# A change to a kernel

A Trainium2 kernel in Tile. Each change is traced through the code before it is run; then its result is given, and at the end why.

## The inputs

From the reference program:

~~~python
D_MODEL = 1024
BATCH = 1
SEQ = 512
DEPTH = 1
D_FF = 2816
D_PLE = 256
D_GMLP = D_MODEL
N_SGU_GROUPS = 4
CHUNK = 128
D_POOL = D_MODEL
POOL_WINDOWS = (2, 4, 8, 16)
N_POOL_GROUPS = len(POOL_WINDOWS)
D_IN = 2 * D_GMLP + D_POOL + 2 * D_MODEL
EPS = 1e-6
PLE_DIM = 256
D_MIX = D_MODEL
HEAD_DIM = 64
RMS_EPS = 1e-6
CONV_W = D_MIX // 4
CONV_K = 3
NSA_HEADS = 6
NSA_KV_HEADS = 2
NSA_GROUP = NSA_HEADS // NSA_KV_HEADS
NSA_W = NSA_HEADS * HEAD_DIM
NSA_KV_W = NSA_KV_HEADS * HEAD_DIM
CMP_BLOCK = 32
CMP_STRIDE = 16
SLC_BLOCK = 64
SLC_TOPK = 16
WIN = 512
Q_BLOCK = 128
FORCE_SCORE = 1e4
DIL_PAIRS = ((128, 1), (512, 4), (2048, 16))
DIL_HEADS_PER_PAIR = 2
DIL_HEADS = DIL_HEADS_PER_PAIR * len(DIL_PAIRS)
DIL_W = DIL_HEADS * HEAD_DIM
DIL_BLOCK = 128
IN_SIZES = ((CONV_W,) * 4
            + (NSA_W,) + (NSA_KV_W,) * 6
            + (NSA_HEADS * 3, NSA_W)
            + (DIL_W,) * 4)
D_IN_2 = sum(IN_SIZES)
_drawn_inputs = setup_inputs
def setup_inputs(seed=0):
    out = dict(first_inputs(seed))
    for name, value in second_inputs(seed + 1).items():
        if name != "x":
            out[name + "_2"] = value
    return out
def setup_inputs(seed=0):
    import zlib
    import numpy as np
    out = dict(_drawn_inputs(seed))
    spreads = {}
    factors = {'ffn1_pre_g': 4.346,
     'ffn1_post_g': 6.114,
     'mix_pre_g': 3.965,
     'sgu_norm_g': 23.774,
     'sgu_b': 8.0,
     'pool_scale': 6.094,
     'mix_post_g': 4.649,
     'ffn2_pre_g': 7.28,
     'ffn2_post_g': 8.0,
     'ple_pre_g': 8.0,
     'ple_post_g': 5.193,
     'norm_mix_2': 3.697,
     'conv_b_2': 34.098,
     'cmp_pe_2': 3.257,
     'p_2': 4.297,
     'w_ple_gate_2': 6.116,
     'w_ple_proj_2': 4.275}
    for name, (base, spread) in spreads.items():
        noise = np.random.default_rng([zlib.crc32(name.encode()), seed]).standard_normal(out[name].shape)
        drawn = base * np.exp(spread * noise) if base else spread * noise
        out[name] = __import__('jax').numpy.asarray(drawn.astype(out[name].dtype))
    for name, factor in factors.items():
        out[name] = (out[name] * factor).astype(out[name].dtype)
    return out
~~~

## The kernel

This version passes the check below. Parts that the changes do not touch are left out, as marked.

~~~python
import contextlib
from contextlib import ExitStack
import concourse.bass as bass
import concourse.tile as tile
from concourse import mybir
from concourse.masks import make_identity
from concourse._compat import with_exitstack
F32 = mybir.dt.float32
F32R = mybir.dt.float32r
I32 = mybir.dt.int32
AF = mybir.ActivationFunctionType
OP = mybir.AluOpType
AX = mybir.AxisListType
P = 128
T = 512
D = 1024
DK = D // P
FF = 2816
FK = FF // P
EPS = 1e-6
NEG = -1e30
HALVES = ((0, 256), (256, 512))
ALL = ((0, 512),)
G_FFN1_PRE, G_FFN1_POST, G_MIX_PRE, G_SGU, G_POOL, G_MIX_POST = 0, 8, 16, 24, 32, 40
# ... lines 25 to 29 left out
class Weights:
    def __init__(self, nc, pool, ahead, bufs, raw_bufs, act):
        self.nc, self.pool, self.ahead, self.bufs, self.raw_bufs = nc, pool, ahead, bufs, raw_bufs
# ... lines 33 to 35 left out
    def add(self, pieces, nk, ncols, units):
        r = len(self.specs)
        self.specs.append((pieces, nk, ncols))
        for u in units or [None]:
            self.plan.append((r, u))
# ... lines 41 to 100 left out
    def ensure(self, n):
        while self.made < min(self.used + n, len(self.plan)):
            self._make()
    def fill(self, n):
        while (self.made < min(self.used + n, len(self.plan))
               and self.plan[self.made][1] is not None):
            self._make()
    def next(self, fill=True):
        self.ensure(1)
        n = self.used
        self.used += 1
        if fill:
            self.fill(self.ahead)
        return self.ready.pop(n)
@with_exitstack
def kernel_body(ctx: ExitStack, tc: tile.TileContext, a: dict, out: bass.AP):
# ... lines 117 to 119 left out
    cp = ctx.enter_context(tc.tile_pool(name="consts", bufs=1))
# ... lines 121 to 124 left out
    pp = ctx.enter_context(tc.tile_pool(name="psum", bufs=8, space=bass.MemoryType.PSUM))
    uid = [0]
    def nm(s):
        uid[0] += 1
        return f"{s}_{uid[0]}"
    def act(dt=F32):
        return ap_.tile([P, T], dt, tag="a", name=nm("a"))
    def tmp(dt=F32):
        return tp.tile([P, T], dt, tag="t", name=nm("t"))
    def small(n, dt=F32):
        w = 16 if n <= 16 else 96
        return sp.tile([P, w], dt, tag=f"s{w}", name=nm("s"), bufs=24 if w == 16 else 4)[:, :n]
    def psum():
        return pp.tile([P, 512], F32, tag="ps", name=nm("ps"))
    W = Weights(nc, wp, 3, 4, 2, act)
    def add_ffn(g, u, d, f0):
# ... lines 141 to 143 left out
        for m in range(0, D, 256):
# ... lines 145 to 147 left out
    def w2(c0, n, **kw):
        W.block(w2in, 0, 8, c0, n, **kw)
# ... lines 150 to 153 left out
    cols(a["w_in"], 3 * D, 3 * D + 512, True)
    for c in range(2):
        for k0 in (0, 4):
            src = a["w_in"][k0 * P:(k0 + 4) * P, D + 512 * c:D + 512 * c + 512]
            W.add([(0, src.rearrange("(k p) c -> p k c", p=P))], 4, 512,
                  [(0, 2, 0, 512), (2, 4, 0, 512)])
    cols(a["w_in"], 3 * D + 512, 4 * D)
    cols(a["w_in"], 0, D)
    cols(a["w_in"], 2 * D, 2 * D + 512)
    cols(a["w_out_a"], 0, D)
    cols(a["w_in"], 2 * D + 512, 3 * D)
    cols(a["w_in"], 4 * D, 4 * D + 512)
    W.block(a["pool_w"].rearrange("g k c -> (g k) c"), 0, 8, 0, 256)
    cols(a["w_in"], 4 * D + 512, 4 * D + 768)
    cols(a["w_out_b"], 0, 512)
    cols(a["w_in"], 4 * D + 768, 5 * D)
    cols(a["w_out_b"], 512, D)
    cols(a["w_o"], 0, D)
    add_ffn("ffn2_w_gate", "ffn2_w_up", "ffn2_w_down", 0)
    cols(a["ple_w_gate"], 0, 512, True)
    W.block(a["ple_w_proj"], 0, 2, 0, D, 512)
    cols(a["ple_w_gate"], 512, D)
    w2(C_KC, 256, act=True)
    W.add([(0, w2in[:, C_KS:C_KS + 128].rearrange("(k p) c -> p k c", p=P)),
# ... lines 178 to 180 left out
    for k0, nk, units in ((0, 6, ((0, 3), (3, 6))), (6, 2, ((0, 2),))):
        rows = w2in[k0 * P:(k0 + nk) * P]
        W.add([(0, rows[:, C_VS:C_VS + 128].rearrange("(k p) c -> p k c", p=P)),
# ... lines 184 to 192 left out
    for k0 in (0, 4):
        rows = w2in[k0 * P:(k0 + 4) * P]
        W.add([(0, rows[:, C_DV:C_DV + 384].rearrange("(k p) c -> p k c", p=P))],
# ... lines 196 to 198 left out
    W.block(a["w_ple_proj_2"], 0, 2, 0, D, 512)
    cols(a["w_out_2"], 0, 512, True)
    cols(a["w_out_2"], 512, D)
    for c in (0, 512):
        for k0 in (0, 4):
            rows = a["w_ple_gate_2"][k0 * P:(k0 + 4) * P, c:c + 512]
            W.add([(0, rows.rearrange("(k p) c -> p k c", p=P))], 4, 512,
                  None if c == 0 else [(0, 2, 0, 512), (2, 4, 0, 512)])
    g0row = tmp()[0:8, :P]
# ... lines 208 to 221 left out
    ident = cp.tile([P, P], F32, name="ident")
    make_identity(nc, ident)
    ones = cp.tile([P, 1], F32, name="ones")
    nc.vector.memset(ones, 1.0)
    mhalf = cp.tile([P, 4], F32, name="mhalf")
    nc.vector.memset(mhalf, -0.5)
    nc.scalar.activation(tmp()[:, :1], ones, AF.Copy)
    grow = tmp()[0:96, :P]
    for i, n in enumerate(("ffn1_pre_g", "ffn1_post_g", "mix_pre_g", "sgu_norm_g", "pool_scale",
                           "mix_post_g", "ffn2_pre_g", "ffn2_post_g", "ple_pre_g", "ple_post_g",
                           "norm_mix_2")):
        nc.gpsimd.dma_start(grow[8 * i:8 * i + 8, :], a[n].rearrange("(r c) -> r c", c=P))
    nc.gpsimd.dma_start(grow[88:94, :], a["conv_w_2"].rearrange("k (r c) -> (k r) c", c=P))
    nc.gpsimd.dma_start(grow[94:96, :], a["conv_b_2"].rearrange("(r c) -> r c", c=P))
    pads = [cp.tile([P, 16 + T], F32, name=f"pad{i}") for i in range(3)]
    for p in pads:
# ... lines 238 to 244 stand in the diff
        nc.scalar.activation(hi, src, AF.Copy, scale=gc)
        nc.vector.scalar_tensor_tensor(lo, src, gc, hi.bitcast(F32), op0=OP.mult, op1=OP.subtract)
    split = lambda src, hi, lo: W.split(hi, lo, src)
    def pair():
        return act(F32R), act(F32R)
    def power(col):
        nc.gpsimd.tensor_tensor(col, col, mhalf[:, :col.shape[1]], op=OP.pow)
    def col_to_row(col):
        ps = psum()
        for i in range(col.shape[1]):
            nc.tensor.transpose(ps[:, i * P:(i + 1) * P], col[:, i:i + 1].to_broadcast([P, P]), ident)
        return ps[:, :col.shape[1] * P]
    def mm_k(ps, parts, v, first, last, c0=0, t0=0, t1=T):
# ... lines 258 to 261 left out
    def mm(ps, unit, xs, k0, first, last, c0=0, t0=0, t1=T):
        nk = len(unit)
        for k in range(nk):
            mm_k(ps, unit[k], xs[k0 + k], first and k == 0, last and k == nk - 1, c0, t0, t1)
# ... lines 266 to 272 left out
                                 stop=last and k == nk - 1 and j == 2)
    def unit_mm(xs):
        ps = S.slot if S.slot is not None else psum()
        S.slot = None
        side, S.side = S.side, []
        u = W.next(S.fill)
        for k in range(DK):
            mm_k(ps, u[k], xs[k], k == 0, k == DK - 1)
            for job in side[len(side) * k // DK:len(side) * (k + 1) // DK]:
# ... lines 282 to 294 stand in the diff
            self.acc = act()
            self.row = act()
            self.seen = set()
            self.late = []
            self.col = [None] * 4
        def add(self, src, hf, eng, late=False):
            t0, t1 = HALVES[hf] if hf is not None else (0, T)
            new = {0, 1} if hf is None else {hf}
            if not new & self.seen:
                self.seen |= new
                nc.scalar.activation(self.acc[:, t0:t1], src, AF.Square)
            else:
                sq, acc = tmp()[:, :t1 - t0], self.acc[:, t0:t1]
                nc.scalar.activation(sq, src, AF.Square)
                self.late.append(lambda: eng.tensor_tensor(acc, acc, sq, op=OP.add))
                if not late:
                    self.flush()
        def flush(self):
            while self.late:
                self.late.pop(0)()
        def column(self, hf):
            ps = psum()
            for i in range(2):
                t = (2 * hf + i) * P
                nc.tensor.matmul(ps[:, i:i + 1], self.acc[:, t:t + P], ones, start=True, stop=True)
            c = small(2)
            nc.vector.tensor_scalar(c, ps[:, :2], 1.0 / D, EPS, op0=OP.mult, op1=OP.add)
            power(c)
            self.c = c
            for i in range(2):
                self.col[2 * hf + i] = c[:, i:i + 1]
# ... lines 326 to 331 stand in the diff
    S.slot, S.fill, S.side = None, True, []
    warm = psum()
    def warm_up(n):
        for _ in range(n):
            nc.tensor.transpose(warm[:, :P], ident, ident)
    warm_up(8)
    pg = psum()
    nc.tensor.transpose(pg[:, :8], g0row, ident[:8, :8])
    nc.vector.tensor_copy(G0, pg[:, :8])
    xs = [pair() for _ in range(DK)]
    units0 = [[], []]
    S.open = [psum() for _ in range(4)]
    def open_k(k, units, pss, xs, t0=0, t1=T, hf=0):
        for u in range(4):
            mm_k(pss[u][:, t0:t1], units[u // 2][k], xs[k], k == 0, k == DK - 1, (u % 2) * P, t0, t1)
    norm0 = Norm()
    prev = None
    for k in range(DK + 1):
        if k < DK:
# ... lines 351 to 356 left out
                for j in range(2):
                    units0[j] += W.split_act([raw0[j][q]])
        if k == 1:
            warm_up(4)
        if k:
            nc.scalar.activation(h[k - 1], prev, AF.Copy)
            norm0.add(h[k - 1], None, nc.vector)
            if k < DK:
                open_k(k - 1, units0, S.open, xs)
# ... lines 366 to 381 stand in the diff
            p()
        tail_evac(0)
        fnorm.flush()
        nn = Norm()
        xs = [None] * DK
# ... lines 387 to 411 stand in the diff
        fnorm.column(0)
        hook("column")
        W.ensure(2)
        b[2 + w0]()
        fnorm.to_row(0)
        hook("row")
        for p in b[3 + w0:]:
# ... lines 419 to 455 stand in the diff
        def gate_evac(ps):
            s = tmp()
            nc.vector.tensor_tensor(s, ps, row, op=OP.mult)
            nc.scalar.activation(s, s, AF.Silu)
            nc.gpsimd.tensor_tensor(s, s, row, op=OP.mult)
            return s
        def up_evac(ps, s):
            nc.vector.tensor_tensor(s, ps, s, op=OP.mult)
            hid.append(pair())
# ... lines 465 to 485 stand in the diff
            pss = [psum(), psum()]
            for k0 in (0, 8, 16):
# ... lines 488 to 495 stand in the diff
            u = W.next()
            for hf, (t0, t1) in enumerate(HALVES):
                mm(pss[hf][j], u, hid, 0, True, False, t0=t0, t1=t1)
        us = [W.next(False) for _ in range(4)]
        if extra is not None:
            W.load_act(2, 2)
        def part(x, hf, k):
            t0, t1 = HALVES[hf]
# ... lines 504 to 514 stand in the diff
    def staged(stages, items, extra=None, flush=None):
        for step in range(len(items) + len(stages) - 1):
            if flush is not None:
                flush()
            for j, stage in reversed(list(enumerate(stages))):
                if 0 <= step - j < len(items):
                    stage(*items[step - j])
            if extra and step in extra:
                extra[step]()
    def last_units(n, src, evac):
        us = [W.next(False) for _ in range(n)]
        pss = [[psum()[:, t0:t1] for _ in range(n)] for t0, t1 in HALVES]
        def part(j, hf, k):
            t0, t1 = HALVES[hf]
            mm(pss[hf][j], us[j][k:k + 4], src, k, k == 0, k == 4, t0=t0, t1=t1)
        def tail_evac(hf):
            staged(evac, [(8 - n + j, pss[hf][j], hf) for j in range(n)])
        return [[lambda j=j, hf=hf, k=k: part(j, hf, k) for j in range(n) for k in (0, 4)]
                for hf in range(2)], tail_evac
    def mixer():
        xs, row = S.xs, S.row
# ... lines 536 to 538 left out
        nc.gpsimd.affine_select(ws_raw, ws_raw, pattern=[[0, 4], [-1, P]], base=0,
                                channel_multiplier=1, compare_op=OP.is_ge, fill=0.0)
        nc.gpsimd.dma_start(bbc, bass.AP(tensor=a["sgu_b"].tensor, offset=a["sgu_b"].offset,
                                         ap=[[0, P], [1, T]]))
        icnt = small(16)
# ... lines 544 to 546 left out
        def sig(ps):
            s = act()
            nc.vector.tensor_tensor(s, ps, row, op=OP.mult)
            nc.scalar.activation(s, s, AF.Sigmoid)
            return s
        vn = [[act(), act()] for _ in range(4)]
        norm = S.norm
        def v_evac(t, c, ps):
            nc.scalar.activation(vn[t][c], ps, AF.Gelu_apprx_tanh, scale=norm.col[t])
        us = [W.next(False), W.next(False)]
        W.ensure(2)
        us += [W.next(False), W.next(False)]
        for t in range(4):
# ... lines 560 to 570 stand in the diff
        pss = [psum() for _ in range(4)]
        for q in range(4):
            u = W.next()
            for t in range(4):
                mm_tok(pss[t], u, xs, 2 * q, t, q == 0, q == 3)
        for t in range(4):
            v_evac(t, 1, pss[t])
        for m in range(4):
            sga.append(sig(unit_mm(xs)))
        ps = psum()
        for g in range(4):
            nc.tensor.transpose(ps[:, g * P:(g + 1) * P], ws_raw[:, g * P:(g + 1) * P], ident)
        nc.scalar.activation(wsT, ps, AF.Copy)
        for i in range(4):
            st = small(12)
            for c in range(2):
                nc.vector.bn_stats(st[:, 6 * c:6 * c + 6], vn[i][c])
            mv = small(2)
            nc.vector.bn_aggr(mv, st.rearrange("p (c s) -> p c s", c=2))
            r = small(1)
            nc.vector.tensor_scalar(r, mv[:, 1:2], EPS, None, op0=OP.add)
            power(r)
# ... lines 593 to 596 left out
        def gated(m, u):
# ... lines 598 to 603 left out
            s = tmp()
            nc.vector.scalar_tensor_tensor(
                s.rearrange("p (c t) -> p c t", c=4), pv.rearrange("p (c t) -> p c t", c=4),
                gcol(G_SGU, m), bbc[:, None, g * P:(g + 1) * P].to_broadcast([P, 4, P]),
                op0=OP.mult, op1=OP.add)
# ... lines 609 to 611 left out
        us = []
        def u_evac(ps):
            u = act()
            nc.vector.tensor_tensor(u, ps, row, op=OP.mult)
            nc.scalar.activation(u, u, AF.Gelu_apprx_tanh)
            us.append(u)
        diff = [None] * DK
        def pool_evac(m, ps):
            w = 2 << (m // 2)
            cpad = pads[m % 3]
            nc.vector.tensor_tensor(cpad[:, 16:], ps, row, op=OP.mult)
            cur = cpad
            others = [q for q in pads if q is not cpad]
            step = 1
            while step < w:
                nxt = others[0] if cur is not others[0] else others[1]
                (nc.gpsimd if step > 1 else nc.vector).tensor_tensor(
                    nxt[:, 16:], cur[:, 16:], cur[:, 16 - step:16 - step + T], op=OP.add)
                cur = nxt
                step *= 2
            return m, w, cpad, cur
        def pool_diff(m, w, cpad, cur):
            d = tmp()
# ... lines 635 to 641 left out
        for m in range(DK):
            u_evac(unit_mm(xs))
            if m >= 2:
                gated(m - 2, us[m - 2])
        sums = []
        for m in range(4):
            ps = unit_mm(xs)
            if m < 2:
                gated(6 + m, us[6 + m])
            if m:
                pool_diff(*sums.pop())
            sums.append(pool_evac(m, ps))
        ya = []
        for m in range(DK):
            ps = unit_mm(av)
            nc.vector.tensor_tensor(sga[m], ps, sga[m], op=OP.mult)
            ya.append(sga[m])
            if m == 0:
                pool_diff(*sums.pop())
        sgb = []
        for m in range(4, DK):
            ps = unit_mm(xs)
            if m > 4:
                pool_diff(*sums.pop())
            sums.append(pool_evac(m, ps))
        for m in range(4):
            sgb.append(sig(unit_mm(xs)))
            if m == 0:
                pool_diff(*sums.pop())
        bs = [None] * DK
        for j in range(2):
            u = W.next()
            for g in range(4):
                ps = psum()
                mm(ps, u[2 * g:2 * g + 2], diff, 2 * g, True, True)
                m = 2 * g + j
                bs[m] = pair()
                split_gain(ps, gcol(G_POOL, m), *bs[m])
        y = []
        for q in range(2):
            sgb += [sig(unit_mm(xs)) for _ in range(2)]
            for j in range(4):
                m = 4 * q + j
                ps = unit_mm(bs)
                nc.vector.tensor_tensor(sgb[m], ps, sgb[m], op=OP.mult)
# ... lines 687 to 704 stand in the diff
        for i in range(2):
            nc.gpsimd.dma_start(raw[i].rearrange("p (i c) -> p i c", i=2),
                                src[i * 256:(i + 1) * 256].rearrange("(i p) c -> p i c", p=P))
        return raw
    def split_p(raw):
        res = []
        for k in range(2):
            ps = psum()
            for i in range(4):
                o = (i % 2) * 256 + k * P
                nc.tensor.transpose(ps[:, i * P:(i + 1) * P], raw[i // 2][:, o:o + P], ident)
            res.append(pair())
            split(ps, *res[-1])
        return res
    def ple():
        xs, row = S.xs, S.row
        ps_ = S.p
        e = []
        def proj(u, j):
            ps = psum()
# ... lines 725 to 737 stand in the diff
            t0, t1 = HALVES[hf] if hf is not None else (0, T)
            live[m] = tmp()[:, :t1 - t0]
            nc.vector.tensor_tensor(live[m], ps, row[:, t0:t1], op=OP.mult)
        def sigmoid(m, ps, hf):
# ... lines 742 to 773 stand in the diff
        pss = [[psum()[:, t0:t1] for _ in range(4)] for t0, t1 in HALVES]
        def part(j, hf, k):
            t0, t1 = HALVES[hf]
            mm(pss[hf][j], us[j][k:k + 4], xs, k, k == 0, k == 4, t0=t0, t1=t1)
        def tail_evac(hf):
            staged(stages, [(4 + j, pss[hf][j], hf) for j in range(4)])
        def st(j, *which):
# ... lines 781 to 790 stand in the diff
        def F(n=1):
            for _ in range(n):
                rest()
                if fill:
                    fill.pop(0)()
        def rest():
            for job in [late.pop(0) for _ in range(len(late))]:
                job()
        def scaled(ps, func=None):
            t = act()
            nc.vector.tensor_tensor(t, ps, row, op=OP.mult)
            if func is not None:
                nc.scalar.activation(t, t, func)
            return t
        def feat(func=None):
            return scaled(unit_mm(xs), func)
# ... lines 807 to 811 left out
        def masked(ps, i, n0, n1, mask, mx, dst):
            nc.vector.tensor_tensor_reduce(dst, ps[:, :n1 - n0], mask, op0=OP.add, op1=OP.min,
                                           scale=-0.125, scalar=3e38, accum_out=mx[:, i:i + 1])
        def causal_scores(passes, mask):
            t = [act() for _ in range(3)]
            ss = [t[0][:, 384:512], t[1][:, 0:256], t[0][:, 0:384], t[2]]
            mx = small(4)
            p01 = psum()
            pss = [p01[:, 0:256], p01[:, 256:512], psum(), psum()]
            for i in range(4):
                score(pss[i], passes, i, 0, (i + 1) * P)
            for i in range(4):
                masked(pss[i], i, 0, (i + 1) * P, mask[:, 384 - i * P:], mx, ss[i])
            return ss, mx
        def exps(ss, mx):
            den = small(4)
            for i in range(4):
                nc.scalar.activation(ss[i], ss[i], AF.Exp, bias=mx[:, i:i + 1], scale=-1.0,
# ... lines 830 to 834 left out
        def transposes(ss):
            pts = [psum() for _ in range(3)]
# ... lines 837 to 860 left out
        def join(t, po, e):
            dst, oth = slice(64 * e, 64 * e + 64), slice(64 - 64 * e, 128 - 64 * e)
            nc.scalar.activation(t[dst, :], po[oth, :], AF.Copy)
            nc.vector.tensor_tensor(t[dst, :], po[dst, :], t[dst, :], op=OP.add)
        def gated(t, z, eng=nc.vector):
            eng.tensor_tensor(t, t, z, op=OP.mult)
            return t
        y = [None] * DK
# ... lines 869 to 871 left out
        w1, cw2 = [], cp.tile([P, 2, 64], F32, name="cw2")
        fold = cp.tile([P, P], F32, name="fold")
        def load_cmp():
            perow = tmp()[0:32, :P]
            nc.gpsimd.dma_start(perow, a["cmp_pe_2"].rearrange("s (j l) e -> (s j) (l e)", l=2))
            for s in range(2):
                w1.append([act(), act()])
                src = a["cmp_w1_2"][s].rearrange("(h q j p) f -> q h p j f", h=2, q=2, p=P)
                for q in range(2):
                    dst = w1[s][q].rearrange("p (j h f) -> p h j f", j=4, h=2)
# ... lines 882 to 891 left out
        def kv_raw(raw):
            k = [act()[:, :264].rearrange("p (j n) -> p j n", j=4) for _ in range(2)]
            src = raw.rearrange("p (n j x) -> p x j n", j=8, x=2)
            for q in range(2):
                for g in range(2):
                    for x in range(2):
# ... lines 898 to 901 left out
                        else:
                            nc.scalar.activation(d, v, AF.Copy)
# ... lines 904 to 909 left out
        sT = cp.tile([P, 64], F32, name="sT")
        def compress(s, job=None):
            pc, both = psum(), small(96)
            nc.gpsimd.memset(both, 0.0)
            first = [lambda j=j: nc.tensor.matmul(
                pc[:, :66], w1[s][j // 4][:, (j % 4) * P:(j % 4) * P + P], kx[s][j // 4][:, j % 4],
# ... lines 916 to 919 left out
            def halves():
                nc.vector.tensor_copy(both[0:64, 0:64], pc[0:64, 0:64])
                nc.scalar.activation(both[64:128, 1:65], pc[64:128, 2:66], AF.Copy)
            none = lambda: None
            S.side = [lambda x=x: several(*first[2 * x:2 * x + 2]) for x in range(4)] + [
                halves, none, job or none, none]
            F()
            return both
        def activate(s, both):
# ... lines 929 to 931 left out
            bias = small(2)
            nc.vector.tensor_copy(bias[rows], ps[rows, 0:65:64])
            nc.vector.tensor_tensor(bias[rows, 0:1], bias[rows, 0:1], bias[rows, 1:2], op=OP.add)
            nc.scalar.activation(sT[rows, 0:63], ps[rows, 1:64], AF.Silu, bias=bias[rows, 0:1])
        kcB, vblk = [], []
        def compress_out(both):
# ... lines 938 to 942 left out
            srep = small(96), small(96)
            pk, pv = psum(), psum()
            def turned():
                activate(1, both)
                for g in range(2):
                    nc.vector.tensor_copy(
                        srep[g][64:128].rearrange("p (r n) -> p r n", r=3),
                        sT[64:128, None, 32 * g:32 * g + 32].to_broadcast([64, 3, 32]))
# ... lines 951 to 956 left out
            none = lambda: None
            S.side = [none, none, turned, none, none, none, second_layer, none]
# ... lines 959 to 969 left out
        def keys(br, raw):
            for g in range(2):
                rows = slice(64 * g, 64 * g + 64)
                hh, ll = act(F32R), act(F32R)
                nc.scalar.activation(hh[0:64, :], raw[rows, :], AF.Copy)
                nc.scalar.activation(hh[64:128, :], raw[rows, :], AF.Copy)
                for half in (slice(0, 64), slice(64, 128)):
                    nc.vector.tensor_tensor(ll[half, :], raw[rows, :], hh[rows, :].bitcast(F32),
                                            op=OP.subtract)
                kst[br, g] = (hh, ll)
        nq, qst = [], []
        def queries(c, raw):
            nq.append(raw)
            for e in range(2):
# ... lines 984 to 987 left out
                nc.scalar.activation(q[hr, :], raw[src, :], AF.Copy)
                hq = q
                if g != e:
                    hq = tmp(F32R)
                    nc.scalar.activation(hq[src, :], raw[src, :], AF.Copy)
                nc.vector.tensor_tensor(q[lr, :], raw[src, :], hq[src, :].bitcast(F32),
# ... lines 994 to 996 left out
        gates = cp.tile([P, 4, 18], F32, name="gates")
# ... lines 998 to 1000 left out
        def nsa_values():
            vst.extend(act(F32R) for _ in range(4))
            pss = [psum() for _ in range(4)]
            for q, k0 in enumerate((0, 3, 6)):
                u = W.next()
                for i in range(4):
                    mm_tok(pss[i], u, xs, k0, i, q == 0, q == 2)
            vs = []
            for i in range(4):
                vs.append(tmp()[:, :256].rearrange("p (b e) -> p b e", b=4))
                nc.vector.tensor_scalar(vs[i], pss[i][:, :256].rearrange("p (b e) -> p b e", b=4),
                                        norm.col[i], None, op0=OP.mult)
# ... lines 1013 to 1015 left out
            for i in range(4):
                nc.scalar.activation(gates[:, i, :], pss[i][:, 256:274], AF.Sigmoid,
                                     scale=norm.col[i])
        ps = unit_mm_finish(xs)
        norm = S.norm
        S.perow = load_cmp()
        nc.gpsimd.memset(sT, 0.0)
        bmask = act()
        nc.gpsimd.memset(bmask[:, :384], 0.0)
        nc.gpsimd.affine_select(bmask[:, :256], bmask[:, :256], pattern=[[-1, 256]], base=128,
                                channel_multiplier=1, compare_op=OP.is_ge, fill=NEG)
        nc.gpsimd.affine_select(bmask[:, :256], bmask[:, :256], pattern=[[1, 256]], base=0,
                                channel_multiplier=-1, compare_op=OP.is_ge, fill=NEG)
        cmask = bmask[:, 256:384]
        nc.gpsimd.affine_select(cmask, cmask, pattern=[[P, 4], [-16, 32]], base=-31,
                                channel_multiplier=1, compare_op=OP.is_ge, fill=NEG)
        zmask = act()
        nc.gpsimd.memset(zmask, 0.0)
        nc.gpsimd.affine_select(zmask, zmask, pattern=[[-1, T]], base=384, channel_multiplier=1,
                                compare_op=OP.is_ge, fill=NEG)
        q0, ks, kw, kc, vc = [scaled(t) for t in [ps] + S.open[2:] + S.open[:2]]
        ps = unit_mm(xs)
        queries(0, q0)
        keys("s", ks)
        q1 = scaled(ps)
        keys("w", kw)
        ps = unit_mm(xs)
        queries(1, q1)
        kv_raw(kc)
        q2 = scaled(ps)
        W.fill(4)
        kv_raw(vc)
        queries(2, q2)
        ps = psum()
        nc.tensor.transpose(ps[:, :32], S.perow, ident[:32, :32])
        positions(ps)
        nsa_values()
        conv = {}
        def conv_b(c):
            conv["b", c] = feat()
            nc.gpsimd.tensor_tensor(conv["b", c], conv["b", c], conv["z", c], op=OP.mult)
        def conv_h(c):
            z, o = pads[c][:, 14:], act()
            t = scaled(unit_mm(xs))
            nc.gpsimd.tensor_tensor(z[:, 2:], t, conv["c", c], op=OP.mult)
            def taps():
                nc.vector.tensor_scalar(o, z[:, 2:], G[:, G_CONVW + 4 + c:G_CONVW + 5 + c],
                                        G[:, G_CONVB + c:G_CONVB + c + 1], op0=OP.mult, op1=OP.add)
                for tap in (1, 0):
                    nc.vector.scalar_tensor_tensor(
                        o, z[:, tap:tap + T], G[:, G_CONVW + 2 * tap + c:G_CONVW + 2 * tap + c + 1],
                        o, op0=OP.mult, op1=OP.add)
                nc.gpsimd.tensor_tensor(o, o, conv["b", c], op=OP.mult)
                late.append(lambda: put(c, o))
            late.append(taps)
        dq, dk, dz, nz = [], [], [], []
        def dqk(lst, ps):
            raw = scaled(ps)
            if lst:
                lst.append(pair())
                p = lst[-1]
                late.append(lambda: split(raw, *p))
            else:
                lst.append(raw)
        fill += [lambda: nz.append(feat(AF.Silu))] * 3
        for c in range(2):
            fill.append(lambda c=c: conv.update({("z", c): feat(AF.Silu)}))
        for c in range(2):
            fill.append(lambda c=c: conv_b(c))
        for c in range(2):
            fill.append(lambda c=c: conv.update({("c", c): feat()}))
        fill += [lambda: conv_h(0), lambda: conv_h(1)]
        for lst in (dq, dk):
            for _ in range(3):
                fill.append(lambda lst=lst: dqk(lst, unit_mm(xs)))
        pcT = [None, None]
        def cmp_mm():
            pe = [psum(), psum()]
            pe = [pe[0][:, :256], pe[0][:, 256:], pe[1][:, :256]]
            for c in range(3):
                for i in range(4):
                    S.side.append(lambda c=c, i=i: nc.tensor.matmul(
# ... lines 1098 to 1100 left out
        def cmp_scores(g, pe):
            sc = act()[:, :384]
            for r in range(3):
                hd = 3 * g + r
                nc.vector.tensor_tensor(
                    sc[:, r * P:(r + 1) * P].rearrange("p (i n) -> p i n", i=4),
                    pe[hd // 2].rearrange("p (i x n) -> p i x n", i=4, x=2)[:, :, hd % 2],
                    cmask.rearrange("p (i n) -> p i n", i=4), op=OP.add)
            mx = small(12)
# ... lines 1110 to 1112 left out
            nc.vector.tensor_tensor(s3, s3, mx[:, :, None].to_broadcast([P, 12, 32]), op=OP.subtract)
            nc.scalar.activation(sc, sc, AF.Exp, scale=0.125)
            return sc
        def cmp_probs(g, sc):
            s3 = sc.rearrange("p (x n) -> p x n", n=32)
            den = small(12)
            nc.vector.tensor_reduce(den, s3, axis=AX.X, op=OP.add)
# ... lines 1120 to 1124 left out
            st = act()[:, :384].rearrange("p (i r n) -> p r i n", r=3, i=4)
            nc.vector.tensor_tensor(st, sc.rearrange("p (r i n) -> p r i n", r=3, i=4),
                                    d3[:, :, :, None].to_broadcast([P, 3, 4, 32]), op=OP.mult)
            return st.rearrange("p r i n -> p i r n")
        def cmp_transpose(g, st):
            ps = psum()
            for i in range(4):
                nc.tensor.transpose(ps[0:96, i * P:(i + 1) * P], st[:, i], ident)
# ... lines 1133 to 1156 left out
        def nsa_join(n):
            hd, b = jobs[n]
            if b == 1:
# ... lines 1160 to 1162 left out
                join(joined[c], po.pop(hd), hd % 2)
                if hd % 2:
                    t = gated(joined.pop(c), nz[c], nc.gpsimd)
                    late.append(lambda: put(2 + c, t))
        smask, dvst, dv, dvps = [], [], [], []
        dist = []
        def dil_distance():
            dist.append(ap_.tile([P, T], I32, tag="a", name="dist"))
            nc.gpsimd.iota(dist[0], pattern=[[-1, T]], base=T, channel_multiplier=1)
        def dil_masks():
            for dil in (4, 16):
                it = dist[0] if dil > 4 else ap_.tile([P, T], I32, tag="a", name="dist4")
# ... lines 1175 to 1177 left out
                nc.gpsimd.affine_select(m, m, pattern=[[-1, T]], base=384, channel_multiplier=1,
                                        compare_op=OP.is_ge, fill=NEG)
# ... lines 1180 to 1209 left out
        S.fill = False
        for n in range(12):
# ... lines 1212 to 1224 left out
            if n in (0, 2):
                st = cmp_probs(n // 2, sc[n // 2])
# ... lines 1227 to 1237 left out
        S.fill = True
# ... lines 1239 to 1243 left out
        S.p2raw = load_p(a["p_2"])
# ... lines 1245 to 1337 left out
        S.p2 = split_p(S.p2raw)
# ... lines 1339 to 1362 left out
    def tail_block(y, e2, pss):
# ... lines 1364 to 1374 left out
        tail_mm, tail_evac = last_units(2, y, (evac,))
        for hf in range(2):
# ... lines 1377 to 1386 left out
        for _ in range(4):
            g1 += W.next(False)
        for i in range(4):
            ss = small(3)
            os = [act(), act()]
            def finish(c, c0, c1, ps, x):
# ... lines 1393 to 1405 left out
            col = small(1)
# ... lines 1407 to 1421 left out
        S.p = split_p(S.praw)
    S.load = lambda: setattr(S, "praw", load_p(a["p"]))
# ... lines 1424 to 1450 left out
~~~

## The check

Each version is built for the chip and then run in the instruction-level simulator with its race detector on. The run must end, and the outputs must be finite and agree with the reference within bounds. A version can fail by a data race, a semaphore race, a deadlock, NaN or inf, wrong values, a read of memory that it has not written, or a refusal by the build. The simulator fills memory that was never written with NaN and refuses most reads of bytes that still belong to an earlier tile. Tile gives a tile its slot at its first write; tiles of one tag take their slots in the order in which the code first writes them, while other ready work may be reordered; a deadlock over slots is found when the kernel is built. The race detector takes semaphore waits and drains, with what follows from them, as order. Queue order serves between TensorE's matmuls and transposes, except in the row-tile case below; on another engine it does not order a compute instruction's write after an earlier compute instruction's read, whatever the distance. It also counts as data races, when nothing orders them, two engines on one PSUM bank and 32-partition quadrant, reads included; two matmuls from different row tiles of one tiling mode into one bank and quadrant; and two Pool instructions in which different Q7 cores both read or both write the same 16 partitions, the cores being counted from each operand's start partition. A wait on an engine's compute instruction covers its earlier compute instructions. Most reads of SBUF or PSUM bytes last written under another tensor's name are refused, padding included.

## Change 1, to the kernel above

~~~diff
--- before.py
+++ after.py
@@ -238,7 +238,8 @@
         nc.gpsimd.memset(p[:, :16], 0.0)
     G0 = cp.tile([P, 8], F32, name="gains0")
     G = cp.tile([P, 96], F32, name="gains")
-    h = [cp.tile([P, T], F32, name=f"h{k}") for k in range(DK)]
+    hall = cp.tile([P, DK, T], F32, name="h")
+    h = [hall[:, k, :] for k in range(DK)]
     def gcol(g, k):
         return G[:, g + k:g + k + 1]
     def split_gain(src, gc, hi, lo):
@@ -282,13 +283,10 @@
                 job()
         return ps
     def unit_mm_finish(xs):
-        u = W.next(False)
-        ps = psum()
-        mm(ps, u[:4], xs, 0, True, False)
+        ps = unit_mm(xs)
         S.finish[0]()
-        mm(ps, u[4:], xs, 4, False, True)
-        S.finish[1]()
-        W.fill(W.ahead)
+        none = lambda: None
+        S.side = [none, none, none, S.finish[1], none, none, none, none]
         return ps
     class Norm:
         def __init__(self):
@@ -326,6 +324,17 @@
         def to_row(self, hf):
             t0, t1 = HALVES[hf]
             nc.scalar.activation(self.row[:, t0:t1], col_to_row(self.c), AF.Copy)
+        def column_all(self):
+            ps = psum()
+            for i in range(4):
+                nc.tensor.matmul(ps[:, i:i + 1], self.acc[:, i * P:(i + 1) * P], ones, start=True,
+                                 stop=True)
+            self.c = small(4)
+            nc.vector.tensor_scalar(self.c, ps[:, :4], 1.0 / D, EPS, op0=OP.mult, op1=OP.add)
+            power(self.c)
+            self.col = [self.c[:, i:i + 1] for i in range(4)]
+        def row_all(self):
+            nc.scalar.activation(self.row, col_to_row(self.c), AF.Copy)
     class State:
         pass
     S = State()
@@ -366,16 +375,18 @@
         prev = ps
     W.ensure(3)
     open_k(7, units0, S.open, xs)
-    norm0.column(0)
     S.row, S.xs = norm0.row, xs
     pg = psum()
     nc.tensor.transpose(pg[:, :96], grow, ident[:96, :96])
     nc.vector.tensor_copy(G, pg[:, :96])
     for g in (G_FFN1_POST, G_FFN2_POST):
         nc.vector.tensor_scalar(G[:, g:g + 8], G[:, g:g + 8], 0.5, None, op0=OP.mult)
-    S.finish = (lambda: (norm0.to_row(0), norm0.column(1)), lambda: norm0.to_row(1))
-    def boundary(g_post, g_pre, f, fnorm, tail_mm, tail_evac, w0=0, w1=0, hooks=None):
-        hooks = hooks or {4: [lambda: tail_evac(1)], 5: [fnorm.flush]}
+    S.finish = (norm0.column_all, norm0.row_all)
+    def halves_of_pairs():
+        return [[act().rearrange("p (j t) -> p j t", j=2) for _ in range(4)] for _ in range(2)]
+    def boundary(g_post, g_pre, f, fnorm, tail_mm, tail_evac, w0=0, hooks=None):
+        paired = hooks is None
+        hooks = hooks or {1: [lambda: tail_evac(1)], 3: [fnorm.flush]}
         hook = lambda n: [job() for job in hooks.get(n, [])]
         W.ensure(1)
         for p in tail_mm[0]:
@@ -387,25 +398,33 @@
         us = {}
         def chain(hf, step):
             t0, t1 = HALVES[hf]
-            k = step
-            if k < DK:
-                us[k] = tmp()[:, :t1 - t0]
-                (nc.gpsimd if k % 2 else nc.vector).tensor_tensor(
-                    us[k], f[k][:, t0:t1], fnorm.row[:, t0:t1], op=OP.mult)
-            nn.flush()
-            k = step - 1
-            if 0 <= k < DK:
-                hk = h[k][:, t0:t1]
-                nc.vector.scalar_tensor_tensor(hk, us.pop(k), gcol(g_post, k), hk, op0=OP.mult,
-                                               op1=OP.add)
-                nc.scalar.activation(xs[k][0][:, t0:t1], hk, AF.Copy, scale=gcol(g_pre, k))
-            k = step - 2
-            if 0 <= k < DK:
-                hk = h[k][:, t0:t1]
-                nc.vector.scalar_tensor_tensor(xs[k][1][:, t0:t1], hk, gcol(g_pre, k),
+            q = step - 2
+            for k in (2 * q, 2 * q + 1) if 0 <= q < 4 else ():
+                nc.vector.scalar_tensor_tensor(xs[k][1][:, t0:t1], h[k][:, t0:t1], gcol(g_pre, k),
                                                xs[k][0][:, t0:t1].bitcast(F32), op0=OP.mult,
                                                op1=OP.subtract)
-                nn.add(hk, hf, nc.gpsimd, True)
+            q = step - 1
+            if 0 <= q < 4:
+                u, hq = us.pop(q), hall[:, 2 * q:2 * q + 2, t0:t1]
+                if paired:
+                    nc.vector.tensor_tensor(hq, u, hq, op=OP.add)
+                for k in (2 * q, 2 * q + 1):
+                    hk = h[k][:, t0:t1]
+                    if not paired:
+                        nc.vector.scalar_tensor_tensor(hk, u[:, k % 2], gcol(g_post, k), hk,
+                                                       op0=OP.mult, op1=OP.add)
+                    nc.scalar.activation(xs[k][0][:, t0:t1], hk, AF.Copy, scale=gcol(g_pre, k))
+            q = step
+            if q < 4:
+                us[q] = tmp().rearrange("p (j t) -> p j t", j=2)
+                row = fnorm.row[:, t0:t1]
+                if paired:
+                    nc.vector.tensor_tensor(us[q], f[hf][q],
+                                            row[:, None, :].to_broadcast([P, 2, 256]), op=OP.mult)
+                else:
+                    for j in range(2):
+                        nc.vector.tensor_tensor(us[q][:, j], f[2 * q + j][:, t0:t1], row,
+                                                op=OP.mult)
         b = tail_mm[1]
         for p in b[:2 + w0]:
             p()
@@ -419,37 +438,37 @@
             p()
         for k in range(DK):
             xs[k] = pair()
-        for step in range(5):
+        for step in range(3):
             chain(0, step)
             hook(step)
         units = [W.next(False), W.next(False)]
         pss = [psum() for _ in range(4)]
         opens = lambda hf, ks: [open_k(k, units, pss, xs, *HALVES[hf]) for k in ks]
-        for step in (5, 6):
-            chain(0, step)
-            hook(step)
-        opens(0, range(3 + w1))
+        chain(0, 3)
+        hook(3)
+        opens(0, range(4))
+        chain(0, 4)
+        hook(4)
         fnorm.column(1)
-        for step in range(7, 10):
-            chain(0, step)
-        opens(0, (3 + w1,))
+        chain(0, 5)
+        opens(0, (4,))
         fnorm.to_row(1)
-        opens(0, range(4 + w1, 5))
-        for step in range(8):
+        opens(0, (5, 6, 7))
+        for step in range(6):
             chain(1, step)
-        opens(0, (5, 6, 7))
-        opens(1, (0, 1))
-        nn.flush()
-        nn.column(0)
-        for step in range(8, 10):
-            chain(1, step)
+            if 1 < step:
+                for k in (2 * step - 4, 2 * step - 3):
+                    nn.add(h[k], None, nc.vector, True)
+            if 2 < step:
+                nn.late.pop(0)()
+            if step % 2:
+                opens(1, {1: (), 3: (0, 1, 2, 3), 5: (4, 5, 6)}[step])
+        W.ensure(1)
         nn.flush()
         W.ensure(2)
-        opens(1, (2, 3, 4, 5, 6))
-        nn.to_row(0)
         opens(1, (7,))
         S.xs, S.row, S.norm, S.open = xs, nn.row, nn, pss
-        S.finish = (lambda: nn.column(1), lambda: nn.to_row(1))
+        S.finish = (nn.column_all, nn.row_all)
     def ffn(g_post, g_pre, extra=None):
         xs, row = S.xs, S.row
         hid = []
@@ -465,21 +484,23 @@
             split(s, *hid[-1])
         for fp in range(1, FK // 2):
             sil = []
+            if fp == 1:
+                pss = [unit_mm_finish(xs), unit_mm(xs)]
+                for j in range(2):
+                    sil.append(gate_evac(S.open[j]))
+                for j in range(2):
+                    up_evac(S.open[2 + j], sil[j])
+                sil = []
             for j in range(2):
-                ps = unit_mm_finish(xs) if fp == 1 and j == 0 else unit_mm(xs)
-                if fp == 1 and j == 0:
-                    for i in range(2):
-                        sil.append(gate_evac(S.open[i]))
-                    for i in range(2):
-                        up_evac(S.open[2 + i], sil[i])
-                    sil = []
-                sil.append(gate_evac(ps))
+                sil.append(gate_evac(pss[j] if fp == 1 else unit_mm(xs)))
             for j in range(2):
                 up_evac(unit_mm(xs), sil[j])
         if extra is not None:
             S.load()
-        f = [act() for _ in range(DK)]
+        f = halves_of_pairs()
         fnorm = Norm()
+        def keep(m, ps, hf):
+            nc.scalar.activation(f[hf][m // 2][:, m % 2], ps, AF.Copy, scale=gcol(g_post, m))
         for mp in range(3):
             if mp == 1 and extra is not None:
                 extra()
@@ -488,8 +509,8 @@
                 for j in range(2):
                     mm(pss[j], W.next(), hid, k0, k0 == 0, k0 == 16)
             for j in range(2):
-                nc.scalar.activation(f[2 * mp + j], pss[j], AF.Copy)
                 for hf, (t0, t1) in enumerate(HALVES):
+                    keep(2 * mp + j, pss[j][:, t0:t1], hf)
                     fnorm.add(pss[j][:, t0:t1], hf, nc.gpsimd)
         pss = [[psum(), psum()] for _ in range(2)]
         for j in range(2):
@@ -504,11 +525,10 @@
             mm(pss[hf][x % 2], us[x][k:k + 4], hid, 8 + 8 * (x // 2) + k, False, x > 1 and k == 4,
                t0=t0, t1=t1)
         def tail_evac(hf):
-            t0, t1 = HALVES[hf]
             for j in range(2):
                 fnorm.add(pss[hf][j][:, :256], hf, nc.vector, True)
             for j in range(2):
-                nc.scalar.activation(f[6 + j][:, t0:t1], pss[hf][j][:, :256], AF.Copy)
+                keep(6 + j, pss[hf][j][:, :256], hf)
         boundary(g_post, g_pre, f, fnorm,
                  [[lambda x=x, hf=hf, k=k: part(x, hf, k) for x in range(4) for k in (0, 4)]
                   for hf in range(2)], tail_evac)
@@ -560,11 +580,11 @@
             ps = psum()
             for q in range(4):
                 mm_tok(ps, us[q], xs, 2 * q, t, q == 0, q == 3)
-                if t == 0 and q % 2:
-                    S.finish[q // 2]()
+                if (t, q) in ((0, 3), (1, 1)):
+                    S.finish[t]()
                 if t == 3 and q < 2:
                     W.ensure(q + 1)
-            if t == 0:
+            if t == 1:
                 for p in S.open:
                     sga.append(sig(p))
             v_evac(t, 0, ps)
@@ -687,18 +707,18 @@
                 nc.vector.tensor_tensor(sgb[m], sgb[m], ya[m], op=OP.add)
                 y.append(pair())
                 split(sgb[m], *y[m])
-        f = [act() for _ in range(DK)]
+        f = halves_of_pairs()
         fnorm = Norm()
         def square(m, ps, hf, late=True):
             fnorm.add(ps, hf, nc.vector, late)
         def copy(m, ps, hf):
-            t0, t1 = HALVES[hf]
-            nc.scalar.activation(f[m][:, t0:t1], ps, AF.Copy)
+            nc.scalar.activation(f[hf][m // 2][:, m % 2], ps, AF.Copy,
+                                 scale=gcol(G_MIX_POST, m))
         for m in range(5):
             ps = unit_mm(y)
             for hf, (t0, t1) in enumerate(HALVES):
                 square(m, ps[:, t0:t1], hf, False)
-            nc.scalar.activation(f[m], ps, AF.Copy)
+                copy(m, ps[:, t0:t1], hf)
         boundary(G_MIX_POST, G_FFN2_PRE, f, fnorm, *last_units(3, y, (square, copy)))
     def load_p(src):
         raw = [act(), act()]
@@ -725,13 +745,16 @@
             mm(ps, u, ps_, 0, True, True, c0=j * P)
             e.append(act())
             nc.scalar.activation(e[-1], ps, AF.Copy)
-        S.finish[0]()
         u = W.next(False)
         W.ensure(3)
         nc.scalar.activation(tmp()[:, :1], ones, AF.Sigmoid)
         proj(u, 0)
         proj(u, 1)
+        S.finish[0]()
+        proj(u, 2)
+        proj(u, 3)
         S.finish[1]()
+        u = W.next(False)
         fnorm = Norm()
         live = {}
         def scaled_gate(m, ps, hf):
@@ -742,32 +765,27 @@
             nc.scalar.activation(live[m], live[m], AF.Sigmoid)
         def product(m, ps, hf):
             t0, t1 = HALVES[hf] if hf is not None else (0, T)
-            eng = nc.gpsimd if hf == 1 and m < 7 else nc.vector
-            eng.tensor_tensor(e[m][:, t0:t1], live.pop(m), e[m][:, t0:t1], op=OP.mult)
+            nc.vector.tensor_tensor(e[m][:, t0:t1], live.pop(m), e[m][:, t0:t1], op=OP.mult)
         def square(m, ps, hf):
             t0, t1 = HALVES[hf] if hf is not None else (0, T)
             fnorm.add(e[m][:, t0:t1], hf, nc.gpsimd if hf is None else nc.vector, True)
         stages = (scaled_gate, sigmoid, product, square)
         gate = lambda n, *ms: [stages[n](m, S.open[m], None) for m in ms]
-        gate(0, 0, 1, 2, 3)
+        gate(0, 0, 1)
+        proj(u, 0)
+        gate(0, 2, 3)
+        gate(1, 0, 1)
+        proj(u, 1)
+        gate(2, 0, 1)
+        gate(1, 2, 3)
         proj(u, 2)
-        gate(1, 0, 1)
+        gate(3, 0, 1)
+        gate(2, 2, 3)
+        W.ensure(3)
         proj(u, 3)
-        u = W.next(False)
-        gate(2, 0, 1)
-        gate(1, 2)
-        W.ensure(3)
-        proj(u, 0)
-        gate(1, 3)
-        gate(3, 0)
-        gate(2, 2, 3)
-        proj(u, 1)
-        gate(3, 1, 2)
-        proj(u, 2)
-        gate(3, 3)
+        gate(3, 2, 3)
         fnorm.flush()
         W.make_act()
-        proj(u, 3)
         W.ensure(4)
         W.make_act()
         us = [W.next(False) for _ in range(4)]
@@ -781,10 +799,10 @@
             return [lambda n=n: stages[n](4 + j, pss[1][j], 1) for n in which]
         boundary(G_PLE_POST, G_MIX2, e, fnorm,
                  [[lambda j=j, hf=hf, k=k: part(j, hf, k) for j in range(4) for k in (0, 4)]
-                  for hf in range(2)], tail_evac, 1, 1,
-                 {"column": st(0, 0, 1, 2, 3), "row": [fnorm.flush] + st(1, 0, 1), 0: st(1, 2, 3),
-                  1: [fnorm.flush], 2: st(2, 0, 1), 3: st(2, 2, 3), 4: [fnorm.flush] + st(3, 0, 1),
-                  5: st(3, 2, 3), 6: [fnorm.flush]})
+                  for hf in range(2)], tail_evac, 1,
+                 {"column": st(0, 0, 1, 2, 3), "row": [fnorm.flush] + st(1, 0, 1),
+                  0: st(1, 2, 3) + st(2, 0, 1), 1: [fnorm.flush] + st(2, 2, 3) + st(3, 0, 1),
+                  2: [fnorm.flush] + st(3, 2, 3), 3: [fnorm.flush]})
     def second():
         xs, row = S.xs, S.row
         fill, late = [], []
~~~

### Trace

1. The hunks, in order.
 - `h` becomes slices of one tile, `hall` [P, 8, 512]; the bytes are unchanged in number.
 - `unit_mm_finish` becomes a whole `unit_mm`, then `S.finish[0]()`, and puts `S.finish[1]` in `S.side`.
 - `Norm` gains `column_all` (four columns, one PSUM tile, `small(4)`) and `row_all` (a 512-wide write of `self.row`).
 - The start drops `norm0.column(0)`; `S.finish` becomes `(column_all, row_all)`.
 - `boundary` works on pairs: `us[q]` is a tmp of [P, 2, 256], `f[hf][q]` an act tile, with new hooks. It drops `nn.column(0)` and `nn.to_row(0)`.
 - `ffn` takes two units before evacuating; `keep` folds in the post gain.
 - `mixer` calls finish at (0,3) and (1,1); its `copy` folds in the gain.
 - `ple` reorders projections and gates and supplies new hooks.
 - `second` has no changed line; the last hunk ends with its first lines as context.

2. `hall`: `h[k] = hall[:, k, :]` is [P, 512], as before. `hq = hall[:, 2 * q:2 * q + 2, t0:t1]` is [P, 2, 256] with partitions on dim 0. For q=0 it is h0 and h1; for q=3 it is h6 and h7. The operand `us[q]` has the same shape. `nc.vector.tensor_tensor(hq, u, hq, op=OP.add)` updates SBUF elementwise at identical addresses, which is legal.

3. Is the gain applied exactly once? In `ffn` and `mixer`, `keep` and `copy` scale by `gcol(g_post, m)`, and the paired arm only adds. In `ple`, hooks are given, so `paired` is False; `e` is unscaled and the `scalar_tensor_tensor` multiplies by the gain. The squares come from `pss` or `e`, which are unscaled. Each path applies the gain once.

4. `chain` by hand, hf=0. Step 0 fills us[0]. Step 1 pops us[0], updates h0 and h1, writes xs[0][0] and xs[1][0], and fills us[1]. Step 2 writes xs[0][1] and xs[1][1], then handles pair 1. Step 3 fills us[3]; step 4 pops it; step 5 writes the low halves of xs[6] and xs[7]. `opens(0, range(4))` follows step 3, when pairs 0 and 1 are complete. `opens(0, (4,))` and the group 5, 6, 7 follow step 5. For hf=1, `opens(1, ...)` at step 3 takes 0..3, and at step 5 takes 4, 5, 6; then 7. Every operand is written before it is read.

5. Sums: at hf=1, steps 2..5, `nn.add(h[k], None, ...)` takes k = 0,1 / 2,3 / 4,5 / 6,7. Both halves of h[k] were updated by step 1..4. The first add writes all of `acc`; seven become queued additions. Pops occur at steps 3, 4 and 5, leaving four for `nn.flush()`. Queued squares peak at five. The depth of the tmp pool is in a left-out line, so its slots cannot be counted; in code order the pending pops need no later tmp.

6. `column_all` reads `self.acc[:, i * P:(i + 1) * P]` for i=0..3 against `ones`, giving one PSUM column each with start set, and nothing accumulates across them. `power` runs on Pool over SBUF with `mhalf[:, :4]`, and `mhalf` is [P, 4]. `row_all` copies `col_to_row` of four columns, which is 512 wide, into `row`. This is the only remaining writer of an `nn.row`: `to_row` is still called for `fnorm` only, and the earlier `nn.to_row(0)` is gone.

7. Hence the question for every consumer: has `S.finish[1]` been traced before `row` is read? In `ffn`, `pss = [unit_mm_finish(xs), unit_mm(xs)]`. The first call leaves eight jobs in `S.side`. The second takes them by `side, S.side = S.side, []`; at k=3 the slice is 8*3//8=3 to 4, so `row_all` is emitted inside it. `gate_evac(S.open[j])`, which reads `row`, comes after. That consumer is in order.

8. In `mixer`, `S.finish[t]()` runs at (0,3) and then (1,1). `v_evac(0, 0, ps)` needs `norm.col[0]`, set by `column_all` just before. `sig(p)` reads `row` only under `if t == 1`, after the loop over q. That is in order. The replaced list `self.col` is read through `norm.col[t]` at call time, so the new list is seen.

9. In `ple`, `S.finish[0]()` comes after proj(u, 1), and `S.finish[1]()` after proj(u, 3), before `gate(0, 0, 1)`, whose `scaled_gate` reads `row`. The first `u` serves four projections and the second four, with e[0..7] present before their product. In order.

10. In `second` the unchanged lines are:
 `ps = unit_mm_finish(xs)`, `norm = S.norm`, `S.perow = load_cmp()`, then memsets and selects on `sT`, `bmask`, `zmask`, then
 `q0, ks, kw, kc, vc = [scaled(t) for t in [ps] + S.open[2:] + S.open[:2]]`, and only then `ps = unit_mm(xs)`.
 `scaled` emits `nc.vector.tensor_tensor(t, ps, row, op=OP.mult)`, with `row` bound by `xs, row = S.xs, S.row`.
 Before the change, `unit_mm_finish` itself called `S.finish[1]()`, and `nn.to_row(0)` had already run in `boundary`. Now `row_all` sits at index 3 of `S.side`, and the next `unit_mm` is the one after the five `scaled` calls. So five multiplications read all 512 columns of `nn.row` before any instruction writing it has been traced.

11. Can something between them drain `S.side`? The printed part of `load_cmp` holds DMA loads and slot requests; a few lines near its end are left out, but its role is loading, and the printed lines show no drain. The remaining lines up to `scaled` are Pool memsets and affine selects. Could another write fill `row`? `self.row = act()` in `Norm` allocates only, and the last boundary's `nn` is a new object, so the row of an earlier norm does not serve. Could Tile reorder the later `row_all` before the reads? It derives dependencies from the traced order, so a later write is ordered after earlier reads, not before them. The suspicion does not close.

12. The later `row_all`, at k=3 of the following `unit_mm`, supplies correct data for `q1` and the rest, but too late for q0, ks, kw, kc and vc. At the five reads the tile has had no first write, hence holds no bytes of its own: the slot is either untouched or left by an earlier act tile.

13. Ranking. The early read of `nn.row` in `second` is in the traced order itself, so it holds on every schedule. The tmp slot count in `boundary` remains open for lack of lines and is at most possible. No race was found in the other consumers. The forecast is a read of a tile that was never written; a NaN arriving downstream would only be its consequence.

Verdict before the run: it reads memory that it has not written, or goes out of bounds (chance of passing: 4 in 100).

### Result

The version read memory that it had not written, or went out of bounds.

~~~text
RuntimeError: Attempt to read data for sbuf tensor a_852_8799 (id: 1117) accessed memory that's potentially conflicting with
  - a_762_8194 (line 131, id: 1037)
~~~

## Trying a fix

Step 10 found it: in second the five scaled calls read nn.row before row_all is traced. The refused read names a_852_8799, likely that row, over bytes of a_762_8194 from line 131. The second unit must precede them, paired as in ffn.

~~~diff
--- before.py
+++ after.py
@@ -1036,4 +1036,5 @@
                                      scale=norm.col[i])
         ps = unit_mm_finish(xs)
+        nxt = unit_mm(xs)
         norm = S.norm
         S.perow = load_cmp()
@@ -1053,8 +1054,7 @@
                                 compare_op=OP.is_ge, fill=NEG)
         q0, ks, kw, kc, vc = [scaled(t) for t in [ps] + S.open[2:] + S.open[:2]]
-        ps = unit_mm(xs)
         queries(0, q0)
         keys("s", ks)
-        q1 = scaled(ps)
+        q1 = scaled(nxt)
         keys("w", kw)
         ps = unit_mm(xs)
~~~

The second unit_mm drains S.side, so row_all writes the row before load_cmp and every scaled call. Unit order is unchanged. PSUM holds four open tiles, ps, nxt and the row transpose: seven, or eight with the column tile, within eight slots. The row again takes its act slot before the w1 and mask tiles. A fault later in second that this one hid, or a slot count in left-out lines, remains the main risk. Chance of passing: 86 in 100.

The patched version passed the check.

The run confirms the repair in the build and the simulator; the patched version was not run on a chip. The patch cures the fault: `row_all` is traced inside the moved `unit_mm`, before any `scaled` call, and no hunk of the change is taken back. What must precede the five calls is `row_all`; moving the second unit is one way to get that, not the only one. It gives up tracing the five multiplies ahead of the second unit, so `ps` and the four `S.open` tiles stay occupied across that unit. Which tile the message's first name denotes remains likely only.

## Why change 1 failed

The deciding rule comes from the check's description: Tile gives a tile its slot at its first write, and most reads of bytes that still belong to an earlier tile are refused. Before the change, `nn.to_row(0)` in `boundary` and `S.finish[1]()` inside `unit_mm_finish` wrote both halves first.

A chip would be harmed too (not run): by the traced order the multiplies take another tile's bytes as the norm row, so all five features come out wrong.

The trace in hindsight. The forecast was right, by the real cause. Step 10 decided it; step 11 looked for another writer and step 12 placed `row_all` too late. Recounted: 8*3//8 = 3 and 8*4//8 = 4, so job 3 falls at k=3; queued squares go 1, 3 to 2, 4 to 3, 5 to 4, so a peak of five and four left. Step 11 rested on left-out lines of `load_cmp` and a guess at its role; the refused read and the pass of the patched version fit it. Step 5's open tmp count is settled for the build and simulator, since the patched version leaves `boundary` as the change made it.

To carry over. When a helper's immediate call becomes a job deferred to the next call of another function, list every caller and check that the draining call comes before the first read of what the job writes, especially where an earlier partial write was removed as well.
